# A change to a kernel

A Trainium2 kernel in Tile. Each change is traced through the code before it is run; then its result is given, and at the end why.

## The inputs

From the reference program:

~~~python
D_MODEL = 1024
BATCH = 1
SEQ = 256
DEPTH = 2
CHUNK = 64
Q_BLOCK = 128
HEAD_DIM = 64
ATTN_HEADS = D_MODEL // 128
CONV_GROUPS = D_MODEL // 256
HGRN_HEADS = D_MODEL // 256
CONV_WIDTH = 3
ATTN_W = ATTN_HEADS * HEAD_DIM
CONV_C = CONV_GROUPS * HEAD_DIM
HGRN_W = HGRN_HEADS * HEAD_DIM
D_MIX = ATTN_W + CONV_C + HGRN_W
IN_SIZES = (ATTN_W, ATTN_W, ATTN_W, ATTN_HEADS,
            CONV_C, CONV_C, CONV_C,
            HGRN_W, HGRN_W, HGRN_W, HGRN_W)
D_IN = sum(IN_SIZES)
IN_SPLITS = [int(v) for v in np.cumsum(IN_SIZES)[:-1]]
D_FF = (7 * D_MODEL) // 2
N_EXPERTS = 8
TOP_K = 2
N_DENSE = (DEPTH + 1) // 2
N_MOE = DEPTH // 2
EPS = 1e-6
FORGET_BIAS_MEAN = 3.0
MASK_VALUE = -1e30
MASK_LOG_DECAY = -1e4
TINY = 1e-30
kernel_name = "hybrid_fox_shortconv_hgrn2_moe"
_drawn_inputs = setup_inputs
def setup_inputs(seed: int = 0) -> dict:
    key = jax.random.key(seed)
    ks = jax.random.split(key, 24)
    f32 = jnp.float32
    nrm = lambda k, shape, s: jax.random.normal(k, shape, f32) * s
    return {
        "x": nrm(ks[0], (BATCH, SEQ, D_MODEL), 1.0),
        "norm_mix": 1.0 + nrm(ks[1], (DEPTH, D_MODEL), 0.02),
        "w_in": nrm(ks[2], (DEPTH, D_MODEL, D_IN), D_MODEL ** -0.5),
        "attn_f_bias": FORGET_BIAS_MEAN + nrm(ks[3], (DEPTH, ATTN_HEADS), 0.1),
        "q_norm_gain": 1.0 + nrm(ks[4], (DEPTH, HEAD_DIM), 0.02),
        "k_norm_gain": 1.0 + nrm(ks[5], (DEPTH, HEAD_DIM), 0.02),
        "conv_w": nrm(ks[6], (DEPTH, CONV_WIDTH, CONV_C), CONV_WIDTH ** -0.5),
        "hgrn_lb_logits": nrm(ks[7], (DEPTH, HGRN_W), 0.1),
        "mix_out_gain": 1.0 + nrm(ks[8], (DEPTH, D_MIX), 0.02),
        "w_out": nrm(ks[9], (DEPTH, D_MIX, D_MODEL), D_MIX ** -0.5),
        "norm_ffn": 1.0 + nrm(ks[10], (DEPTH, D_MODEL), 0.02),
        "ffn_w_gate": nrm(ks[11], (N_DENSE, D_MODEL, D_FF), D_MODEL ** -0.5),
        "ffn_w_up": nrm(ks[12], (N_DENSE, D_MODEL, D_FF), D_MODEL ** -0.5),
        "ffn_w_down": nrm(ks[13], (N_DENSE, D_FF, D_MODEL), D_FF ** -0.5),
        "moe_router_w": nrm(ks[14], (N_MOE, D_MODEL, N_EXPERTS), D_MODEL ** -0.5),
        "moe_router_b": nrm(ks[15], (N_MOE, N_EXPERTS), 0.01),
        "moe_w_gate": nrm(ks[16], (N_MOE, N_EXPERTS, D_MODEL, D_FF), D_MODEL ** -0.5),
        "moe_w_up": nrm(ks[17], (N_MOE, N_EXPERTS, D_MODEL, D_FF), D_MODEL ** -0.5),
        "moe_w_down": nrm(ks[18], (N_MOE, N_EXPERTS, D_FF, D_MODEL), D_FF ** -0.5),
    }
def setup_inputs(seed=0):
    import zlib
    import numpy as np
    out = dict(_drawn_inputs(seed))
    spreads = {}
    factors = {'hgrn_lb_logits': 7.13, 'moe_router_b': 14.768, 'k_norm_gain': 2.909}
    for name, (base, spread) in spreads.items():
        noise = np.random.default_rng([zlib.crc32(name.encode()), seed]).standard_normal(out[name].shape)
        drawn = base * np.exp(spread * noise) if base else spread * noise
        out[name] = __import__('jax').numpy.asarray(drawn.astype(out[name].dtype))
    for name, factor in factors.items():
        out[name] = (out[name] * factor).astype(out[name].dtype)
    return out
~~~

## The kernel

This version passes the check below. Parts that the changes do not touch are left out, as marked.

~~~python
from contextlib import ExitStack
import concourse.bass as bass
import concourse.tile as tile
from concourse import mybir
F32 = mybir.dt.float32
F32R = mybir.dt.float32r
BF16 = mybir.dt.bfloat16
I32 = mybir.dt.int32
U32 = mybir.dt.uint32
AF = mybir.ActivationFunctionType
ALU = mybir.AluOpType
AX = mybir.AxisListType
PSUM = bass.MemoryType.PSUM
P = 128
D = 1024
T = 256
KT = D // P
DFF = 3584
# ... lines 19 to 28 stand in the diff
SM_GQ = 48
SM_GK = 50
SM_CONV = 52
SM_LB = 64
SM_RB = 68
SM_FB = 76
SM_WF = 78
SM_WR = 206
SM_N = 270
class Stream:
    def __init__(self, nc, raw, parts):
        self.nc = nc
        self.free = [(lambda: raw.tile([P, 2048], F32, name="raw"), None)] * RAW_BUFS
        self.parts = [parts] * PART_BUFS
        self.ahead, self.limit = AHEAD, None
        self.src, self.raw, self.split = [], {}, {}
        self.n_load = self.n_split = 0
        self.between = []
    def add(self, *halves, fine=False):
        self.src += [(x, fine) for x in halves]
        return len(self.src) // 2 - 1
    def more(self, raw, until=None):
        self.free.append((raw, until))
        self.load()
# ... lines 53 to 58 stand in the diff
            n = a // 2 if fine else a
            for j in range(0, a, n):
                self.nc.sync.dma_start(v[:, j:j + n], x[:, j:j + n])
                if self.between:
                    self.between.pop(0)()
            self.raw[self.n_load] = v, buf
            self.n_load += 1
    def _split(self, engine=None):
# ... lines 67 to 71 left out
        pool = self.parts.pop(0)
        self.parts.append(pool)
        hi, lo = (pool.tile([P, 1024], F32R, name=n)[:, :a * b].rearrange("p (a b) -> p a b", a=a)
                  for n in ("whi", "wlo"))
        self.nc.scalar.activation(hi, s, AF.Copy)
        (engine or self.nc.vector).tensor_tensor(lo, s, hi.bitcast(F32), ALU.subtract)
        self.split[divmod(self.n_split, 4)] = (hi, lo)
        self.n_split += 1
        if h and (buf[1] is None or 2 * (self.n_load + len(self.free)) + 2 <= buf[1]):
            self.free.append(buf)
    def fill(self, engine=None):
        self._split(engine)
    def get(self, c, h):
        want = min(4 * c + h + 1 + self.ahead, self.limit or 2 * len(self.src))
        while self.n_split < want:
            self._split()
        return self.split[c, h]
class Kern:
    def __init__(self, tc, ctx, d):
        self.tc, self.nc, self.d = tc, tc.nc, d
        self.const = ctx.enter_context(tc.tile_pool(name="const", bufs=1))
        self.res = ctx.enter_context(tc.tile_pool(name="res", bufs=1))
        self.raw = ctx.enter_context(tc.tile_pool(name="rawp", bufs=RAW_BUFS))
        parts = ctx.enter_context(tc.tile_pool(name="parts", bufs=PART_BUFS))
        self.blocks = ctx.enter_context(tc.tile_pool(name="blocks", bufs=1))
        self.banks = ctx.enter_context(tc.tile_pool(name="banks", bufs=1, space=PSUM))
        self.st = Stream(self.nc, self.raw, parts)
        self.bg = []
    stage = "all"
    TAGS = dict(z=3, lv=2, S=3)
    def block(self, i, dt=F32):
        return self.blocks.tile([P, 2048], dt, name=f"b{i}")
    def bank(self, tag="S"):
        return self.banks.tile([P, 512], F32, name=tag, bufs=self.TAGS[tag])
    def bank2(self, tag="S"):
        return self.bank(tag).rearrange("p (j t) -> p j t", j=2)
    def tick(self, n=1):
        for _ in range(n):
            if self.bg:
                self.bg.pop(0)()
    def load_x(self):
        nc = self.nc
        self.xT = self.res.tile([P, KT, T], F32, name="xT")
        xv = self.d["xt"].rearrange("(k p) t -> p k t", p=P)
        self.sm = self.const.tile([P, SM_N], F32, name="sm")
        nc.sync.dma_start(self.sm, self.d["small"])
        parts = [lambda a=a, b=b: nc.sync.dma_start(self.xT[:, a:b], xv[:, a:b]) for a, b in ((0, 2), (2, 4), (4, 8))]
        parts.pop(0)()
        self.st.between = parts
    def constants(self, scr, itb):
        nc, c, m = self.nc, self.const, self.mconst
        scr, itb = scr.bitcast(I32), itb.bitcast(I32).rearrange("p (k a b) -> p k a b", k=KT, a=2)
        jp, it, ith = scr[:, 0:P], scr[:, P:2 * P].rearrange("p (k c) -> p k c", k=KT), scr[:104, 256:264]
# ... lines 125 to 127 left out
        nc.vector.memset(self.ones, 1.0 / D)
        self.eps = c.tile([P, 1], F32, name="eps")
        nc.vector.memset(self.eps, EPS)
        nc.gpsimd.iota(jp, pattern=[[1, P]], base=0, channel_multiplier=-1)
        self.ident = c.tile([P, P], F32, name="ident")
        nc.vector.tensor_scalar(self.ident, jp, 0.0, None, ALU.is_equal)
        def later():
            self.identb = m.tile([P, P], BF16, name="identb")
            nc.vector.tensor_scalar(self.identb, jp, 0.0, None, ALU.is_equal)
            self.causal = m.tile([P, P], BF16, name="causal")
            nc.vector.tensor_scalar(self.causal, jp, 0.0, -1e30, ALU.is_gt, ALU.mult)
            self.before = c.tile([P, P], BF16, name="before")
# ... lines 140 to 142 left out
            nc.gpsimd.iota(it, pattern=[[-2, KT], [1, 16]], base=0, channel_multiplier=0)
# ... lines 144 to 188 left out
            mx = lbt[:, 0:2]
# ... lines 190 to 210 left out
        nc.scalar.activation(y, t, AF.Exp, scale=-0.5)
# ... lines 212 to 226 left out
    def token_scale(self, tmp, out):
# ... lines 228 to 238 left out
        R = out.tile([P, T], F32, name="R", bufs=1)
        self.rstd(ms[:, :T], R, out.tile([P, T], F32, name="rs_t", bufs=1))
        pt = self.bank("lv")
        for t in range(2):
            nc.tensor.transpose(pt[:, t * P:(t + 1) * P], R[:, t * P:(t + 1) * P], self.ident)
        rt = out.tile([P, 2], F32, name="rt", bufs=1)
        nc.vector.tensor_copy(rt, pt[:, :T].rearrange("p (t q) -> p t q", t=2)[:, :, 0])
        return R, rt
    def chunk(self, c, h, banks, ticks=1):
        def part(p, bank):
            wh, wl = self.st.get(c, p)
            for n, (o, cols, *tok) in enumerate(bank):
                for i in range(2):
                    hi, lo = h[2 * p + i]
                    f, e = p + i + n == 0, p == 3 and i == 1
                    if tok:
                        ts, = tok
                        ops = ((hi[:, ts], wh[:, i, cols]), (hi[:, ts], wl[:, i, cols]), (lo[:, ts], wh[:, i, cols]))
                    else:
                        ops = ((wh[:, i, cols], hi), (wh[:, i, cols], lo), (wl[:, i, cols], hi))
# ... lines 259 to 264 left out
        for bank in banks:
# ... lines 266 to 268 left out
    def chunk_t(self, c, h, tiles=4, ticks=1):
# ... lines 270 to 273 left out
    def mm(self, out, lhsT, rhs, start, stop):
        self.nc.tensor.matmul(out, lhsT, rhs, start=start, stop=stop, skip_group_check=True)
    def head_scale(self, a, pool, by=None):
# ... lines 277 to 286 left out
    def plan_mixer(self, l):
# ... lines 288 to 291 left out
        plan = {n: self.st.add(w[:, 0:4, a:b], w[:, 4:8, a:b], fine=(l == 0 and n == "rqf"))
# ... lines 293 to 296 left out
    def mixer(self, l, plan, h, hk, next_col):
        nc, tc = self.nc, self.tc
        with ExitStack() as ctx:
# ... lines 300 to 302 left out
            sml = ctx.enter_context(tc.tile_pool(name="mx_sml", bufs=4))
            return self.mixer_body(l, plan, h, hk, next_col, ta, tl, to, sml)
    def mixer_body(self, l, plan, h, hk, next_col, ta, tl, to, sml):
# ... lines 306 to 323 left out
        R = rt = R2 = None
        def scales():
            nonlocal R, rt, R2
            R, rt = self.token_scale(tmp, sml)
# ... lines 328 to 335 left out
        zi, zg = self.bank2("z"), self.bank2("z")
# ... lines 337 to 340 left out
        nc.scalar.activation(rk, sf, AF.Sigmoid, scale=-1.0)
# ... lines 342 to 388 left out
        X = b2[:, 6 * T:8 * T].rearrange("p (u c t) -> p u c t", u=2, c=2)
# ... lines 390 to 398 left out
        mv = [to.tile([P, 2, 2, 2, 64], F32, name="on") for _ in range(2)]
        for t in mv:
            nc.gpsimd.memset(t, 0.0)
        def level(m):
# ... lines 403 to 430 left out
            for u in range(2):
                Av = A[:, u].rearrange("p g (n u m) -> p g n u m", u=2, m=m)[:, :, :, 1]
                mk = self.lmask[m].bitcast(U32).rearrange("p (n m) -> p n m", m=m)
                pv = pl[:, :, u].rearrange("p g (n m) -> p g n m", m=m)
                if m == 1:
                    Av, mk, pv = Av[:, :, :, 0], mk[:, :, 0], pv[:, :, :, 0]
                elif m == 64:
                    Av, mk, pv = Av[:, :, 0], mk[:, 0], pv[:, :, 0]
# ... lines 439 to 455 left out
            s = to.tile([P, 2, T], F32, name="on")
# ... lines 457 to 466 left out
            yn = to.tile([P, 2, T], F32, name="on")
# ... lines 468 to 505 left out
        S = {}
# ... lines 507 to 519 left out
        def attend(n):
# ... lines 521 to 531 left out
            pt = self.bank()
# ... lines 533 to 542 left out
        def over(i):
# ... lines 544 to 577 left out
        for c, ks in plan["o"]:
            self.project(z, c, [yh[k] for k in ks], ks[0] == 6, ks[0] != 6)
        return z if next_col is None else self.residual(z, next_col, hk)
    def project(self, z, c, x, first, last):
        def part(r, b):
            wh, wl = self.st.get(c, r)
# ... lines 584 to 617 left out
    def ffn(self, plan, h, hk, next_col):
        nc, tc = self.nc, self.tc
        g, u, dn = plan
        with ExitStack() as ctx:
            sml = ctx.enter_context(tc.tile_pool(name="ff_sml", bufs=1))
            tp = ctx.enter_context(tc.tile_pool(name="ff_tmp", bufs=4))
            R = None
            def up(b):
                nonlocal R
                zg = self.chunk_t(g[b], h)
                if b == 0:
                    s = self.block(0).rearrange("p (n c t) -> p n c t", n=4, c=2)
                    s = [s[:, n] for n in range(4)]
                    R, _ = self.token_scale(lambda: s.pop(0), sml)
                Rb = R[:, None, :].to_broadcast([P, 2, T])
                gs = []
                for i in range(2):
                    t = tp.tile([P, 2, T], F32, name="ga")
                    nc.vector.tensor_tensor(t, zg[i], Rb, ALU.mult)
                    nc.scalar.activation(t, t, AF.Silu)
                    nc.vector.tensor_tensor(t, t, Rb, ALU.mult)
                    gs.append(t)
                zu = self.chunk_t(u[b], h)
                out = []
                for i in range(2):
                    a = gs[i]
                    nc.vector.tensor_tensor(a, zu[i], a, ALU.mult)
                    ah = tp.tile([P, 2, T], F32R, name="ah")
                    al = tp.tile([P, 2, T], F32R, name="al")
                    nc.scalar.activation(ah, a, AF.Copy)
                    nc.vector.tensor_tensor(al, a, ah.bitcast(F32), ALU.subtract)
                    out += [(ah[:, j], al[:, j]) for j in range(2)]
                return out
            y = []
            def down(b, a):
                if b == 0:
                    y.extend(self.bank2(t) for t in ("S", "S", "S", "lv"))
                self.project(y, dn[b], a, b == 0, b == NB - 1)
            prev = up(0)
            for b in range(NB):
                nxt = up(b + 1) if b + 1 < NB else None
                down(b, prev)
                prev = nxt
# ... lines 661 to 747 stand in the diff
                low(0, 1)
                low(1, 1)
                for step in first[2:4]:
# ... lines 751 to 798 stand in the diff
                    nc.vector.scalar_tensor_tensor(y2[:, 1, c], y[c], gs[:, 0:1], y2[:, 0, c].bitcast(F32), ALU.mult,
                                                   ALU.subtract)
                def add(k):
                    pg = self.bank()
                    for j in range(2):
                        s = slice((k + j) % 4 * P, ((k + j) % 4 + 1) * P)
                        for i in range(2):
# ... lines 806 to 812 stand in the diff
            done = 0
            def after(n, *fns):
                for j, fn in enumerate(fns):
                    due.setdefault(done + n + j, []).append(fn)
            def piece(fn, *args):
                nonlocal done
                fn(*args)
                done += 1
                for fn in due.pop(done, []):
                    fn()
            def limit(n):
# ... lines 824 to 873 stand in the diff
        wr = self.sm[:, SM_WR:SM_WR + 64].rearrange("p (k e) -> p k e", e=NE)
        toks = (slice(0, P), slice(P, T))
        pl, ms = self.bank("lv")[:NE, :T], self.bank("lv")[:, 0:2]
        def logits(b):
            for k in (2 * b, 2 * b + 1):
                self.mm(pl, wr[:, k], h[:, k], k == 0, k == KT - 1)
        hp = {}
        def turn(t, g):
            hp[t, g] = self.bank("z" if (t, g) != (1, 1) else "S")
            for k in range(4):
                nc.tensor.transpose(hp[t, g][:, k * P:(k + 1) * P], h[:, 4 * g + k, toks[t]], self.ident)
        sq = ybuf().bitcast(F32).rearrange("p a b (j t) -> p (a b) j t", j=2)
        sq = [sq[:, b] for b in range(4)]
        def scaled(k):
            g = self.sm[:, SM_GFFN + 8 * l + k:SM_GFFN + 8 * l + k + 1]
            if k % 2:
                nc.scalar.activation(h[:, k], self.xT[:, k], AF.Copy, scale=g)
# ... lines 891 to 894 left out
        def add(b):
            nc.vector.tensor_tensor(sq[0], sq[0], sq[b], ALU.add)
# ... lines 897 to 909 left out
        self.st.fill()
        for t in range(2):
            self.mm(ms[:, t:t + 1], sq[0][:, 0, toks[t]], self.ones[:, 0:1], t == 0, True)
        nc.scalar.activation(plT, pl, AF.Copy)
        pl = self.bank("lv")[:, 0:2 * NE].rearrange("p (t e) -> p t e", t=2)
        for t in range(2):
            nc.tensor.transpose(pl[:, t], plT[:, toks[t]], self.ident[:NE, :NE])
        for t, g in ((0, 0), (1, 0), (0, 1)):
            turn(t, g)
        rt = rp.tile([P, 2], F32, name="rt")
        self.rstd(ms, rt, rp.tile([P, 2], F32, name="rtt"))
        def high(t, g):
            s = slice(g * 512, (g + 1) * 512)
            nc.scalar.activation(hth[:, t, s], hp[t, g], AF.Copy)
        self.st.fill(nc.gpsimd)
        for t, g in ((0, 0), (1, 0), (0, 1)):
            high(t, g)
        def low(t, g):
            s = slice(g * 512, (g + 1) * 512)
            nc.vector.tensor_tensor(htl[:, t, s], hp[t, g], hth[:, t, s].bitcast(F32), ALU.subtract)
        lg = rp.tile([P, 2, NE], F32, name="lg")
        top = rp.tile([P, 2, 8], F32, name="top")
        idx = rp.tile([P, 2, 8], U32, name="idx")
        for t in range(2):
            nc.vector.scalar_tensor_tensor(lg[:, t], pl[:, t], rt[:, t:t + 1], self.sm[:, SM_RB:SM_RB + NE],
                                           ALU.mult, ALU.add)
        for t in range(2):
            nc.vector.max(top[:, t], lg[:, t])
        for t in range(2):
            nc.vector.max_index(idx[:, t], top[:, t], lg[:, t])
        w = rp.tile([P, 2, 2], F32, name="w")
# ... lines 941 to 953 stand in the diff
        self.mm(pp[:, 8:16], self.onesb, selb[:, 0], True, False)
        self.mm(pp[:, 8:16], self.before, selb[:, 1], False, True)
        for t in range(2):
            self.mm(pp[:, 16:24], self.onesb, selb[:, t], t == 0, t == 1)
        turn(1, 1)
        self.st.fill(nc.gpsimd)
# ... lines 960 to 982 stand in the diff
            n_w = 0
            def weights(w, n):
                nonlocal n_w
                for i in range(0, n, n // 2):
                    v = wb[:, n_w % 2 * D:(n_w % 2 + 1) * D].rearrange("p (a b) -> p a b", a=n // 2)
                    n_w += 1
                    nc.sync.dma_start(v, w[:, i:i + n // 2])
                    for j in range(n // 2):
# ... lines 991 to 1001 stand in the diff
                        self.mm(pg, (hi32, lo32)[i % 2][:, i // 2, k * P:(k + 1) * P], S[:, i // 2], i == 0, i == 3)
                    nc.vector.tensor_copy(x[:, k], pg)
                pt = self.bank()
# ... lines 1005 to 1011 stand in the diff
                y = [self.bank("lv"), self.bank("lv")]
                for b in range(NB):
                    c = slice(b * 512, (b + 1) * 512)
                    zz = []
                    for nm in ("gate", "up"):
                        w = d["moe_w_" + nm][0, e].rearrange("(k p) c -> p k c", p=P)[:, :, c]
                        zz.append(self.bank("z"))
                        for q in range(0, KT, 4):
                            for k, v in weights(w[:, q:q + 4], 4):
                                self.mm(zz[-1], x[:, q + k], v, q + k == 0, q + k == KT - 1)
                    nc.scalar.activation(a, zz[0], AF.Silu, scale=gs[:, 1:2])
                    nc.vector.scalar_tensor_tensor(a, zz[1], gs[:, 1:2], a, ALU.mult, ALU.mult)
                    pa = self.bank()
                    for r in range(4):
                        nc.tensor.transpose(pa[:, r * P:(r + 1) * P], a[:, r * P:(r + 1) * P], self.ident)
                    aT = tp.tile([P, 4, P], F32, name="ah")
                    nc.vector.tensor_copy(aT, pa.rearrange("p (r s) -> p r s", r=4))
                    w = d["moe_w_down"][0, e, c].rearrange("(r p) c -> p r c", p=P)
                    for q in range(0, 4, 2):
                        for r, v in weights(w[:, q:q + 2], 2):
                            for i in range(2):
                                self.mm(y[i], aT[:, q + r], v[:, i * 512:(i + 1) * 512], b + q + r == 0,
                                        b == NB - 1 and q + r == 3)
                for i in range(2):
                    nc.vector.tensor_scalar(yb[:, i * 512:(i + 1) * 512], y[i], gs[:, 0:1], None, ALU.mult)
                for k in range(KT):
# ... lines 1038 to 1044 stand in the diff
    def run(self):
        self.load_x()
        pm0 = self.plan_mixer(0)
        pf0 = self.plan_ffn(0)
        pm1 = self.plan_mixer(1)
        pe1 = self.plan_moe(0)
        self.st.load()
        with self.tc.tile_pool(name="mconst", bufs=1) as self.mconst, self.tc.tile_pool(name="hk", bufs=10) as hk:
            h = [self.split_x(SM_GMIX, k, hk) for k in range(KT)]
# ... lines 1054 to 1063 left out
        else:
            for k in range(0, KT, 4):
                self.store(k, 4)
def body(tc, d):
    with ExitStack() as ctx:
        Kern(tc, ctx, d).run()
_WEIGHTS = ["w_in", "w_out", "ffn_w_gate", "ffn_w_up", "ffn_w_down",
            "moe_w_gate", "moe_w_up", "moe_w_down"]
def layout(inputs):
# ... lines 1073 to 1078 left out
    def rows(a):
        return a.reshape(-1, KT, P, 8).transpose(2, 0, 1, 3).reshape(P, -1)
# ... lines 1081 to 1103 left out
~~~

## The check

Each version is built for the chip and then run in the instruction-level simulator with its race detector on. The run must end, and the outputs must be finite and agree with the reference within bounds. A version can fail by a data race, a semaphore race, a deadlock, NaN or inf, wrong values, a read of memory that it has not written, or a refusal by the build. The simulator fills memory that was never written with NaN and refuses most reads of bytes that still belong to an earlier tile. Tile gives a tile its slot at its first write; tiles of one tag take their slots in the order in which the code first writes them, while other ready work may be reordered; a deadlock over slots is found when the kernel is built.

## Change 1, to the kernel above

~~~diff
--- before.py
+++ after.py
@@ -19,10 +19,11 @@
 NB = DFF // 512
 NE = 8
 EPS = 1e-6
-RAW_BUFS = 8
+NBIG = 4
+LEAD = 3
+RAW_BUFS = 5
 PART_BUFS = 5
 AHEAD = 3
-OVERFLOW = 4
 SM_GMIX = 0
 SM_GFFN = 16
 SM_GOUT = 32
@@ -53,6 +54,10 @@
     def load(self):
         while self.free and self.n_load < len(self.src):
             x, fine = self.src[self.n_load]
+            if callable(x):
+                x = x()
+                if x is None:
+                    return
             buf = self.free.pop(0)
             _, a, b = x.shape
             v = buf[0]()[:, :a * b].rearrange("p (a b) -> p a b", a=a)
@@ -661,87 +666,122 @@
             return self.residual(y, next_col, hk)
     def plan_moe(self, j):
         d = self.d
-        blocks = [(e, b) for e in range(NE) for b in range(NB)]
+        more = [(r, b) for r in range(NBIG) for b in range(NB)]
+        less = [(r, b) for r in range(NBIG, NE) for b in range(NB)]
+        blocks, more = more[:LEAD], more[LEAD:]
+        for i, x in enumerate(less):
+            blocks += [x] + more[i:i + 1]
         n = len(blocks)
         steps = [("u", 0)] + [s for i in range(1, n) for s in (("u", i), ("d", i - 1))] + [("d", n - 1)]
         steps.remove(("d", n - 3))
         steps.insert(-2, ("d", n - 3))
         plan = {}
+        self.expert = {}
+        def half(w, r, i, n, c):
+            def view(e):
+                x = w[j].rearrange("e (k p) c -> e p k c", p=P)[e, :, i:i + n, c]
+                return x if r == 0 else x.rearrange("e p k c -> (e p) k c")
+            if r == 0:
+                return view(0)
+            return lambda: view(bass.ds(self.expert[r], 1)) if r in self.expert else None
         for kind, i in steps:
-            e, b = blocks[i]
+            r, b = blocks[i]
             if kind == "u":
                 for m, w in (("g", d["moe_w_gate"]), ("u", d["moe_w_up"])):
-                    x = w[j, e].rearrange("(k p) c -> p k c", p=P)[:, :, b * 512:(b + 1) * 512]
-                    plan[m, e, b] = self.st.add(x[:, 0:4], x[:, 4:8])
+                    plan[m, r, b] = self.st.add(*(half(w, r, q, 4, slice(b * 512, (b + 1) * 512)) for q in (0, 4)))
             else:
-                x = d["moe_w_down"][j, e, b * 512:(b + 1) * 512].rearrange("(r p) c -> p r c", p=P)
-                plan["d", e, b] = self.st.add(x[:, 0:2], x[:, 2:4], fine=(i == n - 1))
+                plan["d", r, b] = self.st.add(*(half(d["moe_w_down"], r, 4 * b + q, 2, slice(0, D)) for q in (0, 2)),
+                                              fine=(i == n - 1))
         return blocks, steps, plan
     def moe(self, l, plan, z):
         nc, tc = self.nc, self.tc
         blocks, steps, plan = plan
         with ExitStack() as ctx:
             big = ctx.enter_context(tc.tile_pool(name="me_big", bufs=1))
-            xp12 = ctx.enter_context(tc.tile_pool(name="me_x12", bufs=1))
-            xp0 = ctx.enter_context(tc.tile_pool(name="me_x0", bufs=1))
-            xbuf = lambda i: (xp12 if i % 3 else xp0).tile([P, 2, KT, P], F32R, name=f"x{i % 3}")
-            ybuf = lambda: xp0.tile([P, 2, 2, 512], F32R, name="y")
+            xps = [ctx.enter_context(tc.tile_pool(name=f"me_x{i}", bufs=1)) for i in range(5)]
+            yp = ctx.enter_context(tc.tile_pool(name="me_y", bufs=1))
+            xbuf = lambda i: xps[i].tile([P, 2, KT, P], F32R, name=f"x{i}")
+            ybuf = lambda: yp.tile([P, 2, 2, 512], F32R, name="y")
             spare = lambda t: t.rearrange("p a k c -> p (a k c)").bitcast(F32)
-            upto = lambda e, b: 4 * plan["d", e, b] + 4
-            self.st.more(lambda: spare(xbuf(0)), upto(1, 3))
-            self.st.more(lambda: spare(xbuf(2)), upto(0, 4))
+            self.st.more(lambda: spare(xbuf(3)), 4 * plan["d", 0, 4] + 4)
+            self.st.more(lambda: spare(xbuf(4)), 4 * plan["g", 1, 0])
             hth = big.tile([P, 2, D], F32R, name="hth")
             htl = big.tile([P, 2, D], F32R, name="htl")
-            gates = big.tile([P, 2, NE, 2], F32, name="gates")
-            sel = big.tile([P, 2, NE], F32, name="sel")
-            pos = big.tile([P, 2, NE], F32, name="pos")
-            cnt = big.tile([P, 1], I32, name="cnt")
+            gates = big.tile([P, 2, NE], F32, name="gates")
+            rgates = big.tile([P, 2, NE, 2], F32, name="rgates")
+            slot = big.tile([P, 2, NE], F32, name="slot")
+            rslot = big.tile([P, 2, NE], F32, name="rslot")
+            room = big.tile([P, NE], F32, name="room")
+            order = big.tile([P, NE], I32, name="order")
+            over = big.tile([P, 1], I32, name="over")
             iot = big.tile([P, P], F32, name="iot")
-            nc.gpsimd.iota(iot, pattern=[[1, P]], base=0, channel_multiplier=0,
+            nc.gpsimd.iota(iot, pattern=[[1, P]], base=1, channel_multiplier=0,
                            allow_small_or_imprecise_dtypes=True)
+            iot2 = big.tile([P, 2, 64], F32, name="iot2")
+            nc.gpsimd.iota(iot2, pattern=[[0, 2], [1, 64]], base=1, channel_multiplier=0,
+                           allow_small_or_imprecise_dtypes=True)
+            iot2 = iot2.rearrange("p a b -> p (a b)")
+            both = big.tile([P, 64], F32, name="both")
+            nc.vector.tensor_tensor(both, self.ident[:, 0:64], self.ident[:, 64:P], ALU.add)
             S = big.tile([P, 2, 2, P], F32R, name="S")
-            def select(e):
+            S2 = big.tile([P, 2, NE - NBIG, P], F32R, name="S2")
+            def select(where, i, r):
                 for t in range(2):
-                    for i in range(2):
-                        nc.vector.tensor_scalar(S[:, t, i], iot, pos[:, t, e + i:e + i + 1],
-                                                sel[:, t, e + i:e + i + 1], ALU.is_equal, ALU.mult)
+                    nc.vector.tensor_scalar(S[:, t, i], iot, where[:, t, r:r + 1], None, ALU.is_equal)
+            def select2(r):
+                for t in range(2):
+                    nc.vector.tensor_scalar(S2[:, t, r - NBIG], iot2, rslot[:, t, r:r + 1], None, ALU.is_equal)
             sTs, xs, acts, ys = {}, {}, {}, {}
-            def gather(e, which=(0, 1)):
-                for i in which:
-                    xs[e + i] = xbuf(e + i + 1)
-                def rows(k, n):
-                    pg = self.bank()
-                    for j in range(2):
-                        for t in range(2):
-                            self.mm(pg[:, j * T:(j + 1) * T], (hth, htl)[n][:, t, (k + j) * P:(k + j + 1) * P],
-                                    S[:, t].rearrange("p a b -> p (a b)"), t == 0, t == 1)
-                    pv = pg.rearrange("p (j a b) -> p j a b", j=2, a=2)
-                    for i in which:
-                        dst = xs[e + i][:, n, k:k + 2]
-                        if e + i > 0 or n == 0:
+            def rows(k, n, rhs):
+                pg = self.bank()
+                for j in range(2):
+                    for t in range(2):
+                        self.mm(pg[:, j * T:(j + 1) * T], (hth, htl)[n][:, t, (k + j) * P:(k + j + 1) * P], rhs(t),
+                                t == 0, t == 1)
+                return pg
+            def back(Sm, i, r):
+                pt = self.bank()
+                for t in range(2):
+                    nc.tensor.transpose(pt[:, t * P:(t + 1) * P], Sm[:, t, i].bitcast(F32), self.ident)
+                for t in range(2):
+                    self.mm(pt[:, 2 * P:2 * P + 2], Sm[:, t, i].bitcast(F32), rgates[:, t, r], t == 0, t == 1)
+                sT = tp.tile([P, T], F32R, name="sT", bufs=4)
+                gs = tp.tile([P, 2], F32, name="gs", bufs=4)
+                nc.scalar.activation(sT, pt[:, 0:2 * P], AF.Copy)
+                nc.vector.tensor_copy(gs, pt[:, 2 * P:2 * P + 2])
+                sTs[r] = (sT, gs)
+            def gather(ranks):
+                for r, x in ranks:
+                    xs[r] = xbuf(x)
+                def step(k, n):
+                    pv = rows(k, n, lambda t: S[:, t].rearrange("p a b -> p (a b)"))
+                    pv = pv.rearrange("p (j a b) -> p j a b", j=2, a=2)
+                    for i, (r, _) in enumerate(ranks):
+                        dst = xs[r][:, n, k:k + 2]
+                        if r > 0 or n == 0:
                             nc.scalar.activation(dst, pv[:, :, i], AF.Copy)
                         else:
                             nc.vector.tensor_copy(dst, pv[:, :, i])
-                def back(i):
-                    pt = self.bank()
-                    for t in range(2):
-                        nc.tensor.transpose(pt[:, t * P:(t + 1) * P], S[:, t, i].bitcast(F32), self.ident)
-                    for t in range(2):
-                        self.mm(pt[:, 2 * P:2 * P + 2], S[:, t, i].bitcast(F32), gates[:, t, e + i], t == 0, t == 1)
-                    sT = tp.tile([P, T], F32R, name="sT", bufs=4)
-                    gs = tp.tile([P, 2], F32, name="gs", bufs=4)
-                    nc.scalar.activation(sT, pt[:, 0:2 * P], AF.Copy)
-                    nc.vector.tensor_copy(gs, pt[:, 2 * P:2 * P + 2])
-                    sTs[e + i] = (sT, gs)
-                return ([lambda k=k, n=n: rows(k, n) for k in range(0, KT, 2) for n in range(2)]
-                        + [lambda i=i: back(i) for i in which])
-            order = {getattr(mybir.EngineType, n) for n in ("PE", "Activation", "DVE")}
-            ctx.enter_context(tc.manual_schedule(engines=order))
+                return [lambda k=k, n=n: step(k, n) for k in range(0, KT, 2) for n in range(2)]
+            def gather2():
+                pair = [xbuf(1), xbuf(2)]
+                for r in range(NBIG, NE):
+                    xs[r] = pair[(r - NBIG) // 2][:, (r - NBIG) % 2]
+                def step(k, n):
+                    pv = rows(k, n, lambda t: S2[:, t, :, 0:64])
+                    pv = pv.rearrange("p (j a b) -> p a j b", j=2, a=4)
+                    for m in range(2):
+                        nc.scalar.activation(pair[m][:, :, k:k + 2, n * 64:(n + 1) * 64], pv[:, 2 * m:2 * m + 2],
+                                             AF.Copy)
+                return [lambda k=k, n=n: step(k, n) for k in range(0, KT, 2) for n in range(2)]
+            order_of = {getattr(mybir.EngineType, n) for n in ("PE", "Activation", "DVE")}
+            ctx.enter_context(tc.manual_schedule(engines=order_of))
             with tc.tile_pool(name="me_route", bufs=1) as rp:
-                low, rest = self.route(l, z, rp, ybuf, hth, htl, gates, sel, pos, cnt, iot)
-                self.st.more(lambda: spare(ybuf()), upto(0, NB - 1))
-                select(0)
-                first = gather(0, (0,))
+                low, rest = self.route(l, z, rp, ybuf, hth, htl, gates, rgates, slot, rslot, room, order, over, iot)
+                self.st.more(lambda: spare(ybuf()), 4 * plan["d", 0, NB - 1] + 4)
+                select(slot, 0, 0)
+                select(slot, 1, 1)
+                first = gather([(0, 0)])
                 low(1, 0)
                 for step in first[0:2]:
                     step()
@@ -751,48 +791,64 @@
                     step()
                 rest()
                 self.st.fill()
+            for r in range(1, NE):
+                self.expert[r] = nc.values_load(order[0:1, r:r + 1], engines=[mybir.EngineType.SP], min_val=0,
+                                                max_val=NE - 1)
             tp = ctx.enter_context(tc.tile_pool(name="me_tmp", bufs=1))
-            def up_piece(z, n, e, b, h):
-                xh, xl = xs[e][:, 0], xs[e][:, 1]
-                wh, wl = self.st.get(plan[n, e, b], h)
+            def up_piece(z, n, r, b, h):
+                wh, wl = self.st.get(plan[n, r, b], h)
                 ks = (2 * h, 2 * h + 1)
-                for x, w in ((xh, wh), (xl, wh), (xh, wl)):
-                    for k in ks:
-                        self.mm(z, x[:, k], w[:, k - 2 * h], h == 0 and k == 0 and x is xh and w is wh,
-                                h == 3 and k == KT - 1 and w is wl)
-            def gate(e, z):
+                if r < NBIG:
+                    ops = [(xs[r][:, i, k], w, k) for i, w in ((0, wh), (1, wh), (0, wl)) for k in ks]
+                else:
+                    ops = [(xs[r][:, k], w, k) for w in (wh, wl) for k in ks]
+                for m, (x, w, k) in enumerate(ops):
+                    self.mm(z, x, w[:, k - 2 * h], h == 0 and m == 0, h == 3 and m == len(ops) - 1)
+            def gate(r, z):
                 a = tp.tile([P, 512], F32, name="a")
-                nc.scalar.activation(a, z, AF.Silu, scale=sTs[e][1][:, 1:2])
-                return a
-            def times(e, z, a):
-                nc.vector.scalar_tensor_tensor(a, z, sTs[e][1][:, 1:2], a, ALU.mult, ALU.mult)
-            def turn(a, extra=None):
+                nc.scalar.activation(a, z, AF.Silu if r < NBIG else AF.Copy, scale=sTs[r][1][:, 1:2])
+                return [a]
+            def up_done(r, z, a):
+                if r < NBIG:
+                    nc.vector.scalar_tensor_tensor(a[0], z, sTs[r][1][:, 1:2], a[0], ALU.mult, ALU.mult)
+                else:
+                    a.append(tp.tile([P, 512], F32, name="au"))
+                    nc.scalar.activation(a[1], z, AF.Copy, scale=sTs[r][1][:, 1:2])
+            def turn(r, a, extra=None):
                 pt = self.bank()
-                for r in range(4):
-                    nc.tensor.transpose(pt[:, r * P:(r + 1) * P], a[:, r * P:(r + 1) * P], self.ident)
-                if extra is not None:
-                    x = xbuf(extra)
-                    ah, al = x[:, 0, 0:4], x[:, 1, 0:4]
-                else:
+                if r < NBIG:
+                    for q in range(4):
+                        nc.tensor.transpose(pt[:, q * P:(q + 1) * P], a[0][:, q * P:(q + 1) * P], self.ident)
                     ah, al = (tp.tile([P, 4, P], F32R, name=n) for n in ("ah", "al"))
-                pv = pt.rearrange("p (r s) -> p r s", r=4)
-                nc.scalar.activation(ah, pv, AF.Copy)
-                nc.vector.tensor_tensor(al, pv, ah.bitcast(F32), ALU.subtract)
-                return ah, al
-            def down_piece(e, b, a, r):
-                ah, al = a
-                if b == 0 and r == 0:
-                    ys[e] = [self.bank("lv"), self.bank("lv")]
-                wh, wl = self.st.get(plan["d", e, b], r)
-                f, z = b == 0 and r == 0, b == NB - 1 and r == 3
-                ops = ((ah, wh), (al, wh), (ah, wl))
-                for c, i in ([(c, i) for c in range(2) for i in range(3)] if z else
-                             [(c, i) for i in range(3) for c in range(2)]):
+                    pv = pt.rearrange("p (r s) -> p r s", r=4)
+                    nc.scalar.activation(ah, pv, AF.Copy)
+                    nc.vector.tensor_tensor(al, pv, ah.bitcast(F32), ALU.subtract)
+                    return ah, al
+                pv = pt.rearrange("p (m r s) -> p m r s", m=2, r=4)
+                for m in range(2):
+                    for q in range(4):
+                        self.mm(pv[:, m, q], a[m][:, q * P:(q + 1) * P], both, True, True)
+                ac = tp.tile([P, 4, 64], F32, name="ac")
+                nc.scalar.activation(ac, pv[:, 0], AF.Silu)
+                nc.vector.tensor_tensor(ac, ac, pv[:, 1], ALU.mult)
+                x = tp.tile([P, 4, P], F32R, name="ah") if extra is None else xbuf(extra)[:, 0, 0:4]
+                nc.scalar.activation(x[:, :, 0:64], ac, AF.Copy)
+                nc.vector.tensor_tensor(x[:, :, 64:P], ac, x[:, :, 0:64].bitcast(F32), ALU.subtract)
+                return x,
+            def down_piece(r, b, a, q):
+                if b == 0 and q == 0:
+                    ys[r] = [self.bank(t) for t in (("lv", "lv") if r < NBIG else ("z", "S"))]
+                wh, wl = self.st.get(plan["d", r, b], q)
+                f, z = b == 0 and q == 0, b == NB - 1 and q == 3
+                ops = ((a[0], wh), (a[1], wh), (a[0], wl)) if r < NBIG else ((a[0], wh), (a[0], wl))
+                n = len(ops)
+                for c, i in ([(c, i) for c in range(2) for i in range(n)] if z else
+                             [(c, i) for i in range(n) for c in range(2)]):
                     x, w = ops[i]
-                    self.mm(ys[e][c], x[:, r], w[:, 0, c * 512:(c + 1) * 512], f and i == 0, z and i == 2)
-            def finish(e):
-                sT, gs = sTs.pop(e)
-                y = ys.pop(e)
+                    self.mm(ys[r][c], x[:, q], w[:, 0, c * 512:(c + 1) * 512], f and i == 0, z and i == n - 1)
+            def finish(r):
+                sT, gs = sTs.pop(r)
+                y = ys.pop(r)
                 y2 = ybuf()
                 for c in range(2):
                     nc.scalar.activation(y2[:, 0, c], y[c], AF.Copy, scale=gs[:, 0:1])
@@ -806,7 +862,7 @@
                             self.mm(pg[:, j * T:(j + 1) * T], y2[:, i, k // 4, s], sT, i == 0, i == 1)
                     nc.vector.tensor_tensor(self.xT[:, k:k + 2], self.xT[:, k:k + 2],
                                             pg.rearrange("p (j t) -> p j t", j=2), ALU.add)
-                    if e == NE - 1:
+                    if r == NE - 1:
                         self.store(k, 2)
                 return [lambda k=k: add(k) for k in range(0, KT, 2)]
             due = {}
@@ -824,50 +880,60 @@
                 self.st.limit = n
             m = self.st.n_split
             limit(m)
-            for j, fns in enumerate((first[4:6], first[6:8], first[8:])):
+            for j, fns in enumerate((first[4:6], first[6:8], [lambda: back(S, 0, 0)])):
                 due[j + 1] = fns + [lambda j=j: limit(m + j + 1 if j < 2 else None)]
+            def selects2():
+                for r in range(NBIG, NE):
+                    select2(r)
+            after(4, selects2, *gather2())
             n = len(blocks)
             turned = {}
             for kind, i in steps:
-                e, b = blocks[i]
+                r, b = blocks[i]
                 if kind == "u":
-                    if (e, b) == (OVERFLOW + 1, 1):
-                        self.overflow(xbuf(e + 2), xbuf(e + 3), tp, ybuf, S, pos, sel, gates, cnt, hth, htl, iot)
+                    if i and blocks[i - 1] == (1, 0):
+                        self.overflow(xbuf(4), xbuf(0), tp, ybuf, S, slot, room, gates, rgates, over, hth, htl, iot)
+                    if r >= NBIG and b == 0:
+                        after(1, lambda r=r: back(S2, r - NBIG, r))
+                    if r in (2, 3) and b == 0:
+                        after(1, lambda r=r: back(S, r - 2, r))
                     zg, zu = self.bank("z"), self.bank("z")
-                    def silu(e=e, i=i, zg=zg):
-                        acts[i] = gate(e, zg)
-                    def up_done(e=e, i=i, zu=zu):
-                        times(e, zu, acts[i])
+                    def gate_done(r=r, i=i, zg=zg):
+                        acts[i] = gate(r, zg)
+                    def both_done(r=r, i=i, zu=zu):
+                        up_done(r, zu, acts[i])
                     for h in range(4):
-                        piece(up_piece, zg, "g", e, b, h)
+                        piece(up_piece, zg, "g", r, b, h)
                     if i:
-                        turned[i - 1] = turn(acts.pop(i - 1), 0 if i == n - 1 else None)
-                    after(1, silu)
+                        turned[i - 1] = turn(blocks[i - 1][0], acts.pop(i - 1), 3 if i == n - 1 else None)
+                    after(1, gate_done)
                     for h in range(4):
-                        piece(up_piece, zu, "u", e, b, h)
+                        piece(up_piece, zu, "u", r, b, h)
                     if i < n - 1:
-                        after(1, up_done)
+                        after(1, both_done)
                     else:
-                        up_done()
+                        both_done()
                 else:
-                    for r in range(4):
-                        piece(down_piece, e, b, turned[i], r)
-                        if (i, r) == (n - 3, 2):
-                            turned[n - 1] = turn(acts.pop(n - 1), 1)
+                    for q in range(4):
+                        piece(down_piece, r, b, turned[i], q)
+                        if (i, q) == (n - 3, 2):
+                            turned[n - 1] = turn(blocks[n - 1][0], acts.pop(n - 1), 4)
                     del turned[i]
                     if b == NB - 1:
-                        adds = finish(e)
-                        if e not in (OVERFLOW, NE - 1):
+                        adds = finish(r)
+                        if r < NE - 1:
                             after(3, *adds)
                         else:
                             for add in adds:
                                 add()
-                    if (e, b) == (0, 4):
-                        after(1, *gather(0, (1,)))
-                    if b == 3 and e % 2 == 1 and e + 1 < NE:
-                        select(e + 1)
-                        after(1, *gather(e + 1))
-    def route(self, l, z, rp, ybuf, hth, htl, gates, sel, pos, cnt, iot):
+                    if (r, b) == (0, 4):
+                        select(rslot, 0, 1)
+                        after(1, *gather([(1, 3)]), lambda: back(S, 0, 1))
+                    if (r, b) == (1, 3):
+                        select(rslot, 0, 2)
+                        select(rslot, 1, 3)
+                        after(1, *gather([(2, 4), (3, 0)]))
+    def route(self, l, z, rp, ybuf, hth, htl, gates, rgates, slot, rslot, room, order, over, iot):
         nc = self.nc
         h = rp.tile([P, KT, T], F32, name="h32")
         plT = rp.tile([NE, T], F32, name="plT")
@@ -941,13 +1007,14 @@
         nc.vector.tensor_tensor(w[:, :, 1], top[:, :, 1], top[:, :, 0], ALU.subtract)
         nc.scalar.activation(w[:, :, 1], w[:, :, 1], AF.Exp)
         xf = rp.tile([P, 2, 2], F32, name="xf")
-        nc.vector.tensor_copy(xf, idx[:, :, 0:2])
+        nc.vector.tensor_scalar(xf, idx[:, :, 0:2], 1.0, None, ALU.add)
         e01 = [rp.tile([P, 2, NE], F32, name=f"e{i}") for i in range(2)]
         for i in range(2):
             nc.vector.tensor_tensor(e01[i], iot[:, None, 0:NE].to_broadcast([P, 2, NE]),
                                     xf[:, :, i:i + 1].to_broadcast([P, 2, NE]), ALU.is_equal)
         selb = rp.tile([P, 2, NE], BF16, name="selb")
         nc.vector.tensor_tensor(selb, e01[0], e01[1], ALU.add)
+        sel = rp.tile([P, 2, NE], F32, name="sel")
         nc.vector.tensor_tensor(sel, e01[0], e01[1], ALU.add)
         pp = self.bank("lv")
         self.mm(pp[:, 0:8], self.before, selb[:, 0], True, True)
@@ -960,23 +1027,49 @@
         high(1, 1)
         self.st.fill(nc.gpsimd)
         low(0, 0)
-        nc.vector.tensor_copy(pos, pp[:, 0:16].rearrange("p (t e) -> p t e", t=2))
+        nc.vector.scalar_tensor_tensor(slot, pp[:, 0:16].rearrange("p (t e) -> p t e", t=2), 1.0, sel, ALU.add,
+                                       ALU.mult)
         def rest():
+            ids = iot[:, 0:NE]
+            key = rp.tile([P, NE], F32, name="key")
+            nc.vector.scalar_tensor_tensor(key, pp[:, 16:24], 8.0, ids, ALU.mult, ALU.subtract)
+            nc.vector.tensor_scalar(key[:, 0:1], key[:, 0:1], 8.0 * (T + 1), None, ALU.add)
+            sq8 = rp.tile([P, NE, NE], F32, name="sq8")
+            nc.vector.tensor_tensor(sq8, key[:, None, :].to_broadcast([P, NE, NE]),
+                                    key[:, :, None].to_broadcast([P, NE, NE]), ALU.is_ge)
+            rank = rp.tile([P, NE], F32, name="rank")
+            nc.vector.tensor_reduce(rank, sq8, AX.X, ALU.add)
+            perm = rp.tile([P, NE, NE], F32, name="perm")
+            nc.vector.tensor_tensor(perm, ids[:, :, None].to_broadcast([P, NE, NE]),
+                                    rank[:, None, :].to_broadcast([P, NE, NE]), ALU.is_equal)
+            nc.vector.tensor_tensor(sq8, perm, ids[:, None, :].to_broadcast([P, NE, NE]), ALU.mult)
+            nc.vector.tensor_reduce(key, sq8, AX.X, ALU.add)
+            nc.vector.tensor_scalar(order, key, -1.0, None, ALU.add)
+            by = rp.tile([P, 2, NE, NE], F32, name="by")
+            def by_rank(out, a):
+                nc.vector.tensor_tensor(by, perm[:, None].to_broadcast([P, 2, NE, NE]),
+                                        a[:, :, None, :].to_broadcast([P, 2, NE, NE]), ALU.mult)
+                nc.vector.tensor_reduce(out, by, AX.X, ALU.add)
+            by_rank(rslot, slot)
             nc.vector.tensor_scalar(w[:, :, 0], w[:, :, 1], 1.0, None, ALU.add)
             nc.vector.reciprocal(w[:, :, 0], w[:, :, 0])
             nc.vector.tensor_tensor(w[:, :, 1], w[:, :, 1], w[:, :, 0], ALU.mult)
             for i in range(2):
                 nc.vector.tensor_tensor(e01[i], e01[i], w[:, :, i:i + 1].to_broadcast([P, 2, NE]), ALU.mult)
-            nc.vector.tensor_tensor(gates[:, :, :, 0], e01[0], e01[1], ALU.add)
-            nc.vector.tensor_copy(gates[:, :, :, 1], rt[:, :, None].to_broadcast([P, 2, NE]))
-            mx = rp.tile([P, 1], F32, name="mx")
-            nc.vector.tensor_reduce(mx, pp[:, 16:24], AX.X, ALU.max)
-            nc.vector.tensor_copy(cnt, mx)
+            nc.vector.tensor_tensor(gates, e01[0], e01[1], ALU.add)
+            by_rank(rgates[:, :, :, 0], gates)
+            nc.vector.tensor_copy(rgates[:, :, :, 1], rt[:, :, None].to_broadcast([P, 2, NE]))
+            nc.vector.tensor_scalar(room, rank, NBIG + 0.5, 64.0, ALU.is_lt, ALU.mult)
+            nc.vector.tensor_scalar(room, room, 64.0, None, ALU.add)
+            nc.vector.tensor_tensor(key, room, pp[:, 16:24], ALU.subtract)
+            mn = rp.tile([P, 1], F32, name="mn")
+            nc.vector.tensor_reduce(mn, key, AX.X, ALU.min)
+            nc.vector.tensor_scalar(over, mn, -1.0, 0.0, ALU.mult, ALU.max)
         return low, rest
-    def overflow(self, xb, wb, tp, ybuf, S, pos, sel, gates, cnt, hth, htl, iot):
+    def overflow(self, xb, wb, tp, ybuf, S, slot, room, gates, rgates, over, hth, htl, iot):
         nc, d = self.nc, self.d
-        n = nc.values_load(cnt[0:1, 0:1], min_val=0, max_val=T)
-        with self.tc.If(n > P):
+        n = nc.values_load(over[0:1, 0:1], min_val=0, max_val=T)
+        with self.tc.If(n > 0):
             xb, wb, yb = (t.bitcast(F32).rearrange("p a k c -> p (a k c)") for t in (xb, wb, ybuf()))
             a = xb[:, 1536:2048]
             x = xb[:, 0:D].rearrange("p (k c) -> p k c", k=KT)
@@ -991,11 +1084,13 @@
                         yield i + j, v[:, j]
             hi32, lo32, Sr = hth.bitcast(F32), htl.bitcast(F32), S[:, 0]
             S = Sr.bitcast(F32)
-            nc.vector.tensor_scalar(iot, iot, float(P), None, ALU.add)
+            nc.vector.tensor_tensor(slot, slot, room[:, None, :].to_broadcast([P, 2, NE]), ALU.subtract)
+            gt = tp.tile([P, 2, 2], F32, name="gt")
+            nc.vector.tensor_copy(gt[:, :, 1], rgates[:, :, 0, 1])
             for e in range(NE):
+                nc.vector.tensor_copy(gt[:, :, 0], gates[:, :, e])
                 for t in range(2):
-                    nc.vector.tensor_scalar(Sr[:, t], iot, pos[:, t, e:e + 1], sel[:, t, e:e + 1],
-                                            ALU.is_equal, ALU.mult)
+                    nc.vector.tensor_scalar(Sr[:, t], iot, slot[:, t, e:e + 1], None, ALU.is_equal)
                 for k in range(KT):
                     pg = self.bank()[:, :P]
                     for i in range(4):
@@ -1005,7 +1100,7 @@
                 for t in range(2):
                     nc.tensor.transpose(pt[:, t * P:(t + 1) * P], S[:, t], self.ident)
                 for t in range(2):
-                    self.mm(pt[:, T:T + 2], S[:, t], gates[:, t, e], t == 0, t == 1)
+                    self.mm(pt[:, T:T + 2], S[:, t], gt[:, t], t == 0, t == 1)
                 sT, gs = xb[:, D:D + T], xb[:, D + T:D + T + 2]
                 nc.vector.tensor_copy(sT, pt[:, 0:T])
                 nc.vector.tensor_copy(gs, pt[:, T:T + 2])
@@ -1038,7 +1133,6 @@
                     pg = self.bank()[:, :T]
                     self.mm(pg, yb[:, k * P:(k + 1) * P], sT, True, True)
                     nc.vector.tensor_tensor(self.xT[:, k], self.xT[:, k], pg, ALU.add)
-            nc.vector.tensor_scalar(iot, iot, float(P), None, ALU.subtract)
     def store(self, k, n):
         ov = self.d["out"].rearrange("(k p) t -> p k t", p=P)
         self.nc.sync.dma_start(ov[:, k:k + n], self.xT[:, k:k + n])
~~~

### Trace

1. Hunks, in order.
 - Constants: `RAW_BUFS` 8 to 5, `NBIG = 4`, `LEAD = 3`, `OVERFLOW` gone.
 - `Stream.load`: a source may be a callable, and `None` stops loading.
 - `plan_moe`: ranks replace experts, small ranks are interleaved with big ones, and weight views are dynamic.
 - `moe` set-up: pools x0..x4 and y; new `rgates`, `rslot`, `room`, `order`, `over`, `iot2`, `both`, `S2`; `iot` has base 1; `gather2` packs 64-slot ranks.
 - `moe` compute: seven `values_load` on SP, two forms of `turn`, tags `au` and `ac`, small-rank `ys` in banks `z` and `S`.
 - Main loop: overflow and gathers move.
 - `route`: 1-based ids and slots; `rest` sorts.
 - `overflow`: subtracts `room` from `slot`, adds `gt`.

2. Block order. `more[:3]` gives (0,0),(0,1),(0,2) at 0..2. Then `less[i]` sits at 3+2i and remaining `more[i]` at 4+2i. So (4,0)=3, (0,4)=6, (0,6)=10, (4,4)=11, (1,0)=12, (4,6)=15, (5,0)=17, (1,3)=18, (2,0)=26, (3,0)=40, (3,6)=52. The last three are (7,4),(7,5),(7,6) at 53..55, and n=56. Every rank's b runs 0..6 in order, so the start and stop flags in `down_piece` hold.

3. Can the stream meet `None` when it needs data? The sources before block 3 are u0, u1, d0, u2, d1: 4+4+2+4+2 = 16 halves, all static (r=0). At most 12 buffers hold unread halves, and five quarters are split before `self.expert` is filled. 14 halves are then loaded, below 16. Where `_split` calls `load` is left out.

4. Dynamic view. `[e, :, i:i+n, c]` with `ds(reg,1)` has shape [1,128,4,512] or [1,128,2,1024]; `(e p)` gives 128 partitions, and both cases fill 2048 floats of a raw tile. For down, i = 4b+q reaches 26 with n=2, ending at 28 = 3584/128. The merged dim has e of size 1, so no stride is lost. The lambda closes over `half`'s own arguments, not the loop variables. Nothing writes the weights in DRAM, so the unknown index cannot race.

5. Sorting. `ids` = 1..8; `key = 8*cnt - ids` is distinct for all experts. Expert 0 gets +2056, so its key is at least 2055, above the 2046 that any other can reach: rank 1 is always expert 0. That makes the static r=0 loads right. `rank[a]` counts b with key[b] >= key[a], giving 1..8. `perm[r,e]` is one where r+1 equals the rank, and `order[r]` sums the id minus 1: 0..7. All are exact small integers. `order` lies in `big`, so the SP reads survive closing `me_route`.

6. Slots. `slot = (pos+1)*sel` is 0 for an unselected token and the iotas start at 1, so no match arises. `xf` adds 1, matching `iot[0:8]`. `select(slot,0,0)` uses expert 0 before ranks exist, and `select(slot,1,1)` fills S's other half, so `rows` reads written bytes. `back(S,0,0)` needs `rgates`, written by `rest()` earlier, and runs at piece 3; `gate_done` for u0 runs at piece 5. `first[4:6]` and `first[6:8]` run after pieces 1 and 2, before h=2 and h=3 read k=4..7.

7. Small ranks. `rows` with `S2[:, t, :, 0:64]` makes 4x64=256 columns per j. The view `p a j b` sliced by rank pairs is [P,2,2,64], equal to the destination `pair[m][:, :, k:k+2, n*64:...]`. Columns 0..63 are high and 64..127 low. Steps 5..12 fill k=0..7; u3 begins after 32 pieces. Each row half of z times wh+wl is scaled by gs, equal in both halves because `iot2` repeats 1..64. `both[p,s]` is one at p=s and p=64+s, so the matmul adds high and low while transposing. Silu and the product follow, then high and low go to columns 0:64 and 64:128. `finish` through sT (both halves equal) adds them again. The arithmetic agrees.

8. The eight `both` matmuls share a bank, each with start. The Trainium skill states that a first matmul clears written-bits over the bank but not data; none accumulates, so all eight regions keep their values. Each new DVE operation has one PSUM input at most.

9. PSUM slots: could long-held `ys` starve z? A small rank holds one z and one S; two z remain for zg and zu. zg of block i is read after its first up piece; zu is read after the first piece of the following step. At d3, zu of u4 plus the new ys make two, with zg already released. At u54,u55 without a d between, zu(54) is read after the first piece of u55, before zu(55). Every S user (`turn`, `back`, `rows`, `add`) is evacuated in the same function, so two S banks suffice. lv is held by one big rank at a time: finish(0) follows d10, rank 1 starts at d12.

10. Overflow sits before u13. Rank 4's z and S are live, leaving two z and two S; lv is free between d10 and d12. `zz` needs two z. x0 was last read at u10; x4 as spare ends before quarter `4*plan["g",1,0]`, so before u12. y: finish(0)'s four adds end within u12. `ah` of block 11 is consumed by d11, and `a` of block 12 is not touched, since overflow's own a is in xb. `slot` is changed but only `rslot` is used later; S is reselected at (1,3).
 Capacity: `room` is 128 or 64 by expert; a fifth rank is at most 512/4 = 128, so at most 64 overflow there, and at most 128 for a big one. `iot` 1..128 covers this. Selected in-room tokens give values <= 0, without match.

11. x buffers. x3 as spare ends by quarter 4·d(0,4)+4; `gather([(1,3)])` starts a piece after d6 and rank 1 starts at u12. x4 and x0 are refilled from d18, used from u26. S holds ranks 2 and 3 until the `back` calls at u26 and u40. Extras 3 and 4 come at the end, after ranks 1 and 2. sT has 4 slots; live at once are 0,4,1 and then 1,5,2, which fits.

12. `a` is one slot: `turn(i-1)` precedes `gate(i)` in code order; `au` likewise. The last blocks use "ah", x3 and x4 separately. Rank 3's adds run during u54, before rank 7's stores, so xT is final then.

13. Space in bytes per partition. Raw -24576, x and y +16384: -8192. Big: S2 4096, iot2 512, both 256, gates -64, rgates 128, sel -64, rslot 64, room 32, order 32: +4992. tmp: au 2048, ac 1024, gt 32 padded: +3104. Net is -96. Route grows 1152 while tmp is not open, net -2048. No phase grows.

14. SP register values live across the `If`. Weight DMAs wait for `order`, which depends on route; weights for blocks 0..2 are static and need no register, so route's `fill` calls do not depend on the wait. No cycle forms.

15. Forecast: no fault followed from the printed lines. The riskiest new access is the register-indexed weight load; `if r in self.expert else None` and `order` in 0..7 close it. Residual doubt is the builder's acceptance of the merged dynamic view and of the three-dimensional `rhs`. A pass is expected.

Verdict before the run: it passes the check (chance of passing: 75 in 100).

### Result

The version deadlocked.

~~~text
DeadlockException: Deadlock detected!
Tile S_8492 (needed by I-8484, BassTileConditionalBlock from kernel.py::1072) is waiting for a slot of tag 'S' (without tag= or offset=, a tile's tag is its name) of pool 'banks' (bufs=3); only 1 of that tag's slots is held (by S_7247), but this control-flow block can't start until as many are free as its body uses.
Tile raw_11819 (needed by I-11820, InstDMACopy from kernel.py::66) is waiting for a slot of tag 'raw' (without tag= or offset=, a tile's tag is its name) of pool 'rawp' (bufs=5); all of that tag's slots are held by raw_8223, raw_8283, raw_8340, raw_8440, raw_8458.
If the tiles on a line above must be live at the same time, raise bufs= for their tag or give some of them another tag.
  line 1194, in kernel: with tile.TileContext(nc) as tc:
~~~

## Trying a fix

The conditional block needs a slot of `S`, a tag with `bufs=3`. One slot is held by `S_7247`, and the block cannot start until as many are free as its body uses. The change moved `overflow` before u13. Rank 4 opened `ys[4]` in `z` and `S` at d3 and keeps both until d15. The body takes a new `S` bank for every `pg`, `pt` and `pa`, and new `z` banks in every block, so it likely asks for all three of each. The five held `raw` slots likely follow: their splits stand behind the block. Moving the call cannot help: from d3 on, a small rank or a big one always holds banks. The body must use two `S` and two `z` tiles, reused throughout. `z` has the same slip. `lv` is free there.

~~~diff
--- before.py
+++ after.py
@@ -1071,4 +1071,6 @@
         n = nc.values_load(over[0:1, 0:1], min_val=0, max_val=T)
         with self.tc.If(n > 0):
+            sb = [self.bank(), self.bank()]
+            zb = [self.bank("z"), self.bank("z")]
             xb, wb, yb = (t.bitcast(F32).rearrange("p a k c -> p (a k c)") for t in (xb, wb, ybuf()))
             a = xb[:, 1536:2048]
@@ -1093,9 +1095,9 @@
                     nc.vector.tensor_scalar(Sr[:, t], iot, slot[:, t, e:e + 1], None, ALU.is_equal)
                 for k in range(KT):
-                    pg = self.bank()[:, :P]
+                    pg = sb[k % 2][:, :P]
                     for i in range(4):
                         self.mm(pg, (hi32, lo32)[i % 2][:, i // 2, k * P:(k + 1) * P], S[:, i // 2], i == 0, i == 3)
                     nc.vector.tensor_copy(x[:, k], pg)
-                pt = self.bank()
+                pt = sb[0]
                 for t in range(2):
                     nc.tensor.transpose(pt[:, t * P:(t + 1) * P], S[:, t], self.ident)
@@ -1111,5 +1113,5 @@
                     for nm in ("gate", "up"):
                         w = d["moe_w_" + nm][0, e].rearrange("(k p) c -> p k c", p=P)[:, :, c]
-                        zz.append(self.bank("z"))
+                        zz.append(zb[len(zz)])
                         for q in range(0, KT, 4):
                             for k, v in weights(w[:, q:q + 4], 4):
@@ -1117,5 +1119,5 @@
                     nc.scalar.activation(a, zz[0], AF.Silu, scale=gs[:, 1:2])
                     nc.vector.scalar_tensor_tensor(a, zz[1], gs[:, 1:2], a, ALU.mult, ALU.mult)
-                    pa = self.bank()
+                    pa = sb[1]
                     for r in range(4):
                         nc.tensor.transpose(pa[:, r * P:(r + 1) * P], a[:, r * P:(r + 1) * P], self.ident)
@@ -1131,5 +1133,5 @@
                     nc.vector.tensor_scalar(yb[:, i * 512:(i + 1) * 512], y[i], gs[:, 0:1], None, ALU.mult)
                 for k in range(KT):
-                    pg = self.bank()[:, :T]
+                    pg = sb[k % 2][:, :T]
                     self.mm(pg, yb[:, k * P:(k + 1) * P], sT, True, True)
                     nc.vector.tensor_tensor(self.xT[:, k], self.xT[:, k], pg, ALU.add)
~~~

The body now needs two `S`, two `z` and two `lv` slots. Rank 4 holds one `S` and one `z`, so each request fits its tag. Every reuse starts with a fresh write after the last read, which Tile orders, and the arithmetic is unchanged. No memory is added. The remaining risks are the block's other tags, such as `ah` and `gt`, and faults that the deadlock hid, above all in the register-indexed weight loads. Chance of passing: 70 in 100.

The patched version passed the check.

The run confirms that the block starts once its body takes two `S` and two `z` banks. It does not show that `z` alone would have blocked, nor that the branch was taken; the patched version was not run on a chip. "Moving the call cannot help" is too strong: no `ys` is open before d0 or after `finish(7)`. "Must use two" is too strong as well: for `S` one would do, and the message names another tag as a cure. The patch cures the fault; inside `overflow` it gives up rotation over a third `S` and a third `z` bank.

## Why change 1 failed

Tile schedules an `If` as one discrete unit. The message adds the rule that decides the case: where the body uses no tile already held in a tag, as many of the tag's slots as the body uses must be free before the block starts, so a bank held across it is subtracted from the tag's total.

Before the change nothing was open there. Down accumulators used `("lv", "lv")` only, `finish(OVERFLOW)` ran its adds at once, and the call stood before block (5,1), ahead of the next expert's first down piece. All three `S` and all three `z` banks could be free.

On a chip. The build stops while the instructions are being ordered, so no program exists and nothing reaches a chip.

The trace in hindsight. Step 10 went wrong after "Rank 4's z and S are live, leaving two z and two S", which is true. It found the held banks, then judged the body as ordinary code, counting the two banks of `zz` and never the `S` requests. It did not ask how a control-flow block reserves slots. The printed `TAGS = dict(z=3, lv=2, S=3)` and the repeated `self.bank()` in the body should have prompted that count.

Step 9 has the same gap: "two S banks suffice" rests on `turn`, `back`, `rows` and `add`, and leaves the body of the `If` out. Step 14's "No cycle forms" considered only the route and the weight registers. Step 15's "no fault followed from the printed lines" went too far: those lines show the `S` bank held across the block.

Step 3's 16 halves hold, and so does step 2's block order, from which the conflict can be read.

To carry over. When a change keeps a pool tile open across a `tc.If`, count the slots of each tag held at that point against all that the body may claim as a unit, not against what its statements hold one at a time.
